# A change to a kernel

A Trainium2 kernel in raw Bass. Each change is traced through the code before it is run; then its result is given, and at the end why.

## The inputs

From the reference program:

~~~python
D_MODEL = 1024
BATCH = 1
SEQ = 512
DEPTH = 4
DEC_BATCH = 8
DEC_SEQ = 4
PAST_LEN = 1024
PAGE_SIZE = 128
N_MIXERS = 3
N_A = (DEPTH + 2) // 3
N_B = (DEPTH + 1) // 3
N_C = DEPTH // 3
DN_ALPHA = (2.0 * DEPTH) ** 0.25
DN_BETA = (8.0 * DEPTH) ** -0.25
EPS = 1e-5
CONV_W = 4
LRU_W = D_MODEL
LRU_BLOCKS = 16
LRU_BS = LRU_W // LRU_BLOCKS
LRU_C = 8.0
ATT_HEADS = 8
ATT_DH = D_MODEL // (2 * ATT_HEADS)
ATT_W = ATT_HEADS * 2 * ATT_DH
Q_BLOCK = 128
SSD_INNER = 2 * D_MODEL
SSD_HEADDIM = 64
SSD_HEADS = SSD_INNER // SSD_HEADDIM
SSD_GROUPS = 8
SSD_HPG = SSD_HEADS // SSD_GROUPS
SSD_STATE = 128
SSD_CONV_DIM = SSD_INNER + 2 * SSD_GROUPS * SSD_STATE
SSD_PROJ = SSD_INNER + SSD_CONV_DIM + SSD_HEADS
SSD_CHUNK = 128
POOL_NUM, POOL_DEN = 5, 4
kernel_name = 'hybrid_rglru_diffattn_ssd_decode_step'
~~~

The reference program's inputs, by name, type and shape:

~~~text
x_prompt: float32 [1, 512, 1024]
x_sample: float32 [8, 4, 1024]
cache_k: float32 [1, 80, 128, 8, 2, 64]
cache_v: float32 [1, 80, 128, 8, 128]
page_table: int32 [8, 8]
state_lru_conv: float32 [2, 8, 3, 1024]
state_lru_h: float32 [2, 8, 1024]
state_ssd_conv: float32 [1, 8, 3, 4096]
state_ssd_h: float32 [1, 8, 32, 64, 128]
ln_g: float32 [4, 1024]
ln_b: float32 [4, 1024]
a_in_w: float32 [2, 1024, 2048]
a_conv_w: float32 [2, 4, 1024]
a_conv_b: float32 [2, 1024]
a_gate_r_w: float32 [2, 16, 64, 64]
a_gate_r_b: float32 [2, 1024]
a_gate_i_w: float32 [2, 16, 64, 64]
a_gate_i_b: float32 [2, 1024]
a_lambda: float32 [2, 1024]
a_out_w: float32 [2, 1024, 1024]
b_in_w: float32 [1, 1024, 4096]
b_lambda: float32 [1, 4, 64]
b_subln_w: float32 [1, 128]
b_out_w: float32 [1, 1024, 1024]
c_in_w: float32 [1, 1024, 6176]
c_conv_w: float32 [1, 4, 4096]
c_conv_b: float32 [1, 4096]
c_dt_bias: float32 [1, 32]
c_a_log: float32 [1, 32]
c_d: float32 [1, 32]
c_norm_w: float32 [1, 2048]
c_out_w: float32 [1, 2048, 1024]
~~~

## The kernel

This version passes the check below. Parts that the changes do not touch are left out, as marked.

~~~python
import itertools
import math
from contextlib import ExitStack, contextmanager
import concourse.bass as bass
from concourse import mybir
F32 = mybir.dt.float32
F32R = mybir.dt.float32r
I32 = mybir.dt.int32
ALU = mybir.AluOpType
ACT = mybir.ActivationFunctionType
AX = mybir.AxisListType
P = 128
D = 1024
KT = D // P
SEQ, NB, DT = 512, 8, 4
NS = NB * DT
T = SEQ + NS
TAPS = 4
HIST = TAPS - 1
WIN = HIST + DT
UW = HIST + SEQ + NB * WIN
# ... lines 22 to 27 left out
QB = SEQ // P
CH = QB + 1
HEADS, DH = 8, 64
PAGES, PAGE = 8, 128
GROUPS, HPG, HD, STATE = 8, 4, 64, 128
SSDH = GROUPS * HPG
INNER = SSDH * HD
CT = INNER // P
CONV_C = INNER + 2 * GROUPS * STATE
NEG = -1e30
LAM_INIT = 0.8 - 0.6 * math.exp(-0.3)
HN = HIST + NB * HIST
AN = HN + 1 + NB
# ... lines 41 to 48 left out
        self.eng, self.sem, self.count = eng, sem, 0
# ... lines 50 to 57 left out
def allocate(nc, ctx):
# ... lines 59 to 67 left out
    with nc.sbuf_tensor("branch", [P, CT, T], F32) as k.out:
# ... lines 69 to 76 left out
    k.ident = sb("ident", [P, P])
    k.tri = sb("tri", [P, P])
    k.ones_d = sb("ones_d", [P, P])
# ... lines 80 to 89 left out
    names = """w_landed0 w_landed1 w_hi w_lo pe_slot p_evac0 p_evac1 s_evac x_ready x_tile
        rows_landed0 rows_landed1 rows_turned rows_read consts chain_act chain_dve chain_pool
        sp_in sp_out params x_split
        gw_landed  conv_done gates_done a_rest a_hist a_tails a_scan a_high a_in a_first a_row al_ready gi_ready q_in ti_ready t_ready rt_ready tg_ready
        tails_turned tails_read tails_out
        out_high ln_pair ln_shift ln_sub ln_sq ln_sum ln_sqs ln_mean ln_var ln_sd ln_inv ln_rows ln_z ln_norm ln_x
        table_in b_params b_consts lam_in lam_exp r_done r_read0 r_read1 s_done s_read x_done x_read
        q_made0 q_made1 k_made0 k_made1 v_made0 v_made1 qs_made p_made x_back k_landed0 k_landed1 v_landed0 v_landed1 tok_ready kv_out tgb_ready pm_ready w_ready sm_ready
# ... lines 98 to 104 stand in the diff
    for name in names:
        k.sem[name] = ctx.enter_context(nc.semaphore(name))
    return k
def load_slot(sp, k, s, par, rows):
    sp.wait_ge(k.sem["w_lo"], s)
    sp.dma_start(k.raw[par][:], rows.rearrange("(k p) n -> p k n", p=P)).then_inc(k.sem[f"w_landed{par}"], 16)
# ... lines 111 to 127 left out
def multiply_slot(pe, k, s, par, use, use_half, upar, mh, ml, between=None):
# ... lines 129 to 185 left out
def prologue_pool(pool, k, chain):
    sem = k.sem
    for t, v in ((k.ident, 0.0), (k.tri, 1.0), (k.ones_d, 1.0 / D), (k.eps, EPS), (k.gw, 0.0), (k.u, 0.0)):
        chain(pool.memset(t[:], v))
    chain(pool.affine_select(out=k.ident[:], in_=k.ident[:], compare_op=ALU.not_equal, fill=1.0,
# ... lines 191 to 194 left out
def prologue_tensor(pe, k, a):
    sem = k.sem
    pe.wait_ge(sem["consts"], 1)
    landed = [0, 0]
    for j, (_, _, n, parts) in enumerate(row_jobs(a)):
# ... lines 200 to 203 left out
        bank = (k.s, k.r)[j % 2]
        for i in range(KT):
            t = pe.transpose(bank[:, i // 4, (i % 4) * n:(i % 4) * n + n],
                             k.rows[j % 2][0:n, i * P:(i + 1) * P], k.ident[0:n, 0:n])
        t.then_inc(sem["rows_turned"], 1)
def prologue_vector(dve, k, a, chain):
    sem = k.sem
    dve.wait_ge(sem["consts"], 1)
    for j, (kind, c, n, _) in enumerate(row_jobs(a)):
        dve.wait_ge(sem["rows_turned"], j + 1)
        bank = (k.s, k.r)[j % 2]
# ... lines 215 to 218 left out
        if j == CH - 1:
# ... lines 220 to 248 left out
def prologue_scalar(act, k, a):
    split_high(act, k, 0, 0, 0)
    act.wait_ge(k.sem["rows_read"], CH)
    act.activation(k.xh[:], k.xT[:], ACT.Copy).then_inc(k.sem["x_split"], 1)
    softplus_scalar(act, k, k.spa[:, :, 0:2 * KT], 1)
def a_sync(sp, k, a, o, j, nxt):
    s0, sem = SLOT_A[j], k.sem
# ... lines 256 to 264 left out
    if 3 * j == k.last:
        for n, v in enumerate((a["ln_g"], a["ln_b"])):
            sp.dma_start(k.ygb[:, n, :], v[k.last:k.last + 1, :].broadcast_to([P, D])).then_inc(sem["y_params"], 16)
# ... lines 268 to 283 left out
def a_tensor(pe, k, j):
    s0, u0, sem = SLOT_A[j], USE_A[j], k.sem
# ... lines 286 to 326 left out
    for q in range(3):
        n = 3 if q < 2 else 2
        t = pe.transpose(k.x[0:n * AN, q * P:(q + 1) * P], k.tails[:, 3 * q:3 * q + n, :].rearrange("p i c -> p (i c)"), k.ident[:, :])
# ... lines 330 to 333 left out
def a_scalar(act, k, j, chain):
    s0, u0, sem = SLOT_A[j], USE_A[j], k.sem
    def split(at):
        split_high(act, k, s0 + at, (s0 + at) // 2, at % 2)
    def row(i):
# ... lines 339 to 342 left out
        bank = k.proj[:, 0]
        act.activation(k.u[:, HIST:HIST + HALF], k.proj_lo[:, 0:HALF], ACT.Copy).then_inc(sem["s_evac"], 1)
        act.activation(k.u[:, HIST + HALF:SROW], bank[:, 0:SEQ - HALF], ACT.Copy)
        act.activation(k.u_s[:, :, HIST:WIN], bank[:, SEQ - HALF:T - HALF].rearrange("p (b t) -> p b t", b=NB),
# ... lines 347 to 392 left out
    if j == 0:
        act.wait_ge(sem["rows_read"], CH + 2)
# ... lines 395 to 417 left out
def a_vector(dve, k, j, chain):
    s0, u0, sem = SLOT_A[j], USE_A[j], k.sem
    first = slice(SEQ, T, DT)
# ... lines 421 to 431 left out
    def convolution(i):
# ... lines 433 to 438 left out
        dve.scalar_tensor_tensor(k.cx[:, SEQ:T].rearrange("p (b t) -> p b t", b=NB), k.u_s[:, :, HIST:WIN], par[:, i, 3:4],
                                 k.conv_s[:, :, 0:DT], ALU.mult, ALU.add).then_inc(sem["conv_done"], 1)
# ... lines 441 to 449 left out
    def scan(i, following):
# ... lines 451 to 466 left out
        dve.tensor_copy(k.tails[:, i, HN:AN], h[:, SEQ - 1:T:DT])
# ... lines 468 to 493 left out
def a_pool(pool, k, j):
    s0, u0, sem = SLOT_A[j], USE_A[j], k.sem
    def low(at):
        split_low(pool, k, s0 + at, at % 2)
    def history(i):
        pool.wait_ge(sem["conv_done"], KT * j + i)
        pool.tensor_copy(k.u_s[:, :, 0:HIST], k.par_a[j][:, i, 8:32].rearrange("p (b t) -> p b t", b=NB)).then_inc(sem["a_hist"], 1)
    def tails(i):
        pool.wait_ge(sem["p_evac0"], u0 // 2 + i + 1)
        rows = k.u[:, UW - (NB + 1) * WIN:UW].rearrange("p (b t) -> p b t", t=WIN)[:, :, DT:WIN]
        pool.tensor_copy(k.tails[:, i, 0:HN].rearrange("p (b t) -> p b t", t=HIST), rows).then_inc(sem["a_tails"], 1)
    if j == 0:
        pool.wait_ge(sem["rows_read"], CH + 2)
# ... lines 507 to 521 left out
def tails_stores(sp, k, o, j):
    sp.wait_ge(k.sem["tails_read"], 2 * j + 2)
    outputs = ((o["lru_conv_prompt"][j, 0], 0, HIST), (o["lru_conv_sample"][j].rearrange("b k d -> (b k) d"), HIST, NB * HIST),
               (o["lru_h_prompt"][j], HN, 1), (o["lru_h_sample"][j], HN + 1, NB))
# ... lines 526 to 533 left out
PAIRS, DUOS = HEADS // 2, NB // 2
def b_slot_order():
    slots = []
    for i in range(PAIRS + 1):
        if i < PAIRS:
            slots += [(i, n, kind, 2 * i + n // 3) for n, kind in enumerate((Q, K, V) * 2)]
        if i:
            slots += [(i, (6 if i < PAIRS else 4) + h, G, 2 * i - 2 + h) for h in range(2)]
    return slots
# ... lines 543 to 556 left out
        self.before = (u, n - 1) if n and units else (v, 7) if n == 0 and carry else None
# ... lines 558 to 610 left out
def layer_b_buffers(k):
# ... lines 612 to 617 left out
    k.qs = [k.sb(f"q_sample{h}", [P, NB, 32]) for h in range(2)]
    k.ktok = k.sb("k_tok", [P, CH, 2, P])
    k.vtok = [k.sb(f"v_tok{j}", [P, CH, 2, P]) for j in range(2)]
# ... lines 621 to 638 left out
    k.qsel = k.sb("q_select", [NS, NB, 32])
    k.negs = k.sb("mask_s", [NS, NS])
    k.cp = k.sb("c_pattern", [P, 3, 4 * DT])
    k.cmat = k.sb("c_matrix", [P, 4 * DT])
# ... lines 643 to 645 left out
    k.table = k.sb("table", [1, NB * PAGES], I32)
# ... lines 647 to 649 left out
def b_sync(sp, k, a, o, nxt):
    sem, s0 = k.sem, SLOT_B
    sp.wait_ge(sem["tails_out"], TAILS_OUT)
    sp.dma_start(k.table[:], a["page_table"].rearrange("(o b) n -> o (b n)", o=1)).then_inc(sem["table_in"], 16)
    sp.dma_start(k.blam[:], a["b_lambda"].rearrange("o a d -> o (a d)").broadcast_to([P, 4 * DH])).then_inc(sem["b_params"], 16)
# ... lines 655 to 660 left out
        both = sp.alloc_register(f"pages{n}")
# ... lines 662 to 667 left out
        both, one = numbers[(n * PAGES + g) // 2], sp.alloc_register(f"page_used{next(uses)}")
# ... lines 669 to 725 left out
def b_pool(pool, k, chain):
    sem = k.sem
# ... lines 728 to 734 left out
    blocks = k.negs[:].rearrange("p (b t) -> p b t", b=NB)
    chain(pool.affine_select(out=blocks, in_=blocks, compare_op=ALU.is_ge, fill=NEG,
                             base=DT - 1, pattern=[[DT, NB], [0, DT]], channel_multiplier=-1))
    sel = k.qsel[:].rearrange("p b (c t) -> p b c t", t=DT)
    chain(pool.affine_select(out=sel, in_=sel, compare_op=ALU.not_equal, fill=1.0,
                             base=0, pattern=[[-DT, NB], [0, 8], [-1, DT]], channel_multiplier=1))
    for m in range(2):
        c = k.cp[:, m, :].rearrange("p (h b t) -> p h b t", h=2, b=2)
        step = pool.affine_select(out=c, in_=c, compare_op=ALU.not_equal, fill=1.0,
                                  base=-DT * m, pattern=[[-32, 2], [-64, 2], [-1, DT]], channel_multiplier=1)
# ... lines 745 to 748 left out
    pool.tensor_tensor(k.xT[:, 0:6, :], k.xh[:, 0:6, :], k.xl[:, 0:6, :], ALU.add).then_inc(sem["x_back"], 1)
    pool.wait_ge(sem["b_head"], PAIRS)
    pool.tensor_tensor(k.xT[:, 6:8, :], k.xh[:, 6:8, :], k.xl[:, 6:8, :], ALU.add).then_inc(sem["x_back"], 1)
    low_parts(pool, k, SLOT_B + 34, 7)
def b_tensor(pe, k):
    sem, s0, u0 = k.sem, SLOT_B, USE_B
# ... lines 755 to 769 left out
    def past_keys(u, n, half):
        pe.wait_ge(sem[f"k_landed{half}"], 64 * (8 * u + n) + 64)
        for q in (2 * half, 2 * half + 1):
            b_may_fill(pe, k, "r", "keys", u, n, q)
            for g in range(2):
                for h in range(2):
                    c = (2 * g + h) * P
                    t = pe.transpose(r_of(k, "keys", u, n, q)[:, c:c + P],
                                     k.kb[half][:, 2 * (q % 2) + g, h * P:(h + 1) * P], k.ident[:])
# ... lines 779 to 790 left out
    def prompt_weights(u, n):
# ... lines 792 to 794 left out
        for g in range(q + 1):
            t = pe.transpose(r_of(k, "weights", u, n)[:, g * P:(g + 1) * P], k.pp[:, 0, g * P:(g + 1) * P], k.ident[:])
# ... lines 797 to 837 left out
    def new_weights(u, d):
        b_may_fill(pe, k, "x", "turn", u, d)
        pe.transpose(k.x[0:NS, 0:P], k.ppn[:], k.ident[:]).then_inc(sem["x_done"], 1)
# ... lines 841 to 857 left out
    def duo_output(u, d):
# ... lines 859 to 861 left out
        pe.matmul(k.x[:, 0:4 * DT], k.vo[:], k.cmat[:], start=True, stop=True).then_inc(sem["x_done"], 1)
    def mean_squares(u, part):
        pe.wait_ge(sem["o_squared"], 2 * u + part + 1)
        b_may_fill(pe, k, "s", "norm", u, part)
        mm = pe.matmul(k.s[:, 0, :], k.ones_d[:], k.sq[0][:, 0, 0:SEQ], start=True, stop=True)
        if part:
            mm = pe.matmul(k.s[:, 1, 0:2 * NS], k.ones_d[:], k.sq[1][:, 0, 0:2 * NS], start=True, stop=True)
        mm.then_inc(sem["s_done"], 1)
    def tokens(i, slot):
        b_may_fill(pe, k, "r", "tokens", i, slot)
        out = r_of(k, "tokens", i, slot)
        if slot < 6:
            src = (k.kf[i % 2] if slot % 3 == K else k.vf)[slot // 3]
            pe.wait_ge(sem[f"k_made{slot // 3}" if slot % 3 == K else f"v_made{slot // 3}"], i + 1)
            for g in range(QB):
                t = pe.transpose(out[:, g * P:(g + 1) * P], src[:, g * P:(g + 1) * P], k.ident[:])
        else:
            for n, src in enumerate((*k.kf[i % 2], *k.vf)):
                t = pe.transpose(out[0:NS, n * P:(n + 1) * P], src[:, SEQ:T], k.ident[:])
        t.then_inc(sem["r_done"], 1)
    def out_part(n, high, heads):
        first, last = heads[0] == 0, heads[-1] == KT - 1
# ... lines 884 to 896 left out
        for i in heads:
# ... lines 898 to 954 left out
def b_scalar(act, k, chain):
    sem, s0, u0 = k.sem, SLOT_B, USE_B
# ... lines 957 to 980 left out
    def sample_queries(u):
        if u:
            b_filled(act, k, "x", "new", u - 1, DUOS - 1)
        for h in range(2):
            for m in range(2):
                lo = slice(64 * m, 64 * m + 64)
                step = copy(k.qs[h][lo, :, 4 * m:4 * m + 4], k.qf[u % 2][h][lo, SEQ:T].rearrange("p (b t) -> p b t", b=NB))
# ... lines 988 to 1051 left out
def b_vector(dve, k, chain):
    sem, s0, u0 = k.sem, SLOT_B, USE_B
# ... lines 1054 to 1109 left out
    def duo_output(u, d):
        b_filled(dve, k, "x", "out", u, d)
        dve.tensor_copy(k.ots[:, :, 2 * DT * d:2 * DT * d + 2 * DT], k.x[:, 0:4 * DT].rearrange("p (h c) -> p h c", h=2)
# ... lines 1113 to 1121 left out
    def maxima(u, n):
# ... lines 1123 to 1125 left out
        chain(dve.tensor_tensor(diagonal, diagonal, k.negq[:].unsqueeze(1).broadcast_to([P, 2, P]), ALU.add))
# ... lines 1127 to 1143 left out
    def normalise(u, part):
# ... lines 1145 to 1148 left out
        if part:
            heads = slice(2 * u, 2 * u + 2)
            pieces.append((k.ots[:], k.rsb[:, SEQ:SEQ + 2 * NS].rearrange("p (h t) -> p h t", h=2), k.gf[:, :, SEQ:T],
                           k.gh[:, heads, SEQ:T], k.gl[:, heads, SEQ:T]))
# ... lines 1153 to 1202 left out
    dve.wait_ge(sem["x_back"], 2)
    out_vector(dve, k, s0 + 32, u0 + 32, 1)
    ln_vector(dve, k, 1, chain)
def c_fill_order():
# ... lines 1207 to 1209 left out
    for i in range(GROUPS + 1):
        slots, units, u = i < GROUPS, i > 0, i - 1
        if units:
            fill("s", ("sums", u, 1))
            fill("r", ("scores", u, 1), ("update", u, 0))
            fill("x", *[("y", u, c) for c in range(CH)])
# ... lines 1216 to 1219 left out
        if slots:
# ... lines 1221 to 1224 left out
        elif slots:
            fill("s", ("totals", 0), ("totals", 1))
        if slots:
            fill("s", ("tokens", i, 1))
        if units:
            fill("r", ("old", u, 2), ("old", u, 3))
            fill("s", ("state", u, 0), ("state", u, 1))
            fill("r", ("state", u, 2), ("state", u, 3))
        if slots:
# ... lines 1234 to 1249 left out
def c_was_read(eng, k, bank, *key):
    n, banks = C_FILL[bank][key], C_BANKS[bank]
    eng.wait_ge(k.sem[f"c{bank}_read{n % banks}"], n // banks + 1)
def c_tile(g, n):
    return (CT + g, CT + GROUPS + g, 2 * g, 2 * g + 1)[n]
def lo_of(k, column=0):
    return k.proj_lo[:, HALF:2 * HALF] if column == 1 else k.proj_lo[:, 0:HALF]
def layer_c_buffers(k):
    k.st0 = k.sb("st0", [P, 2, NB, STATE])
    k.btok = k.sb("b_tok", [P, CH, STATE])
    k.xtok = [k.sb(f"x_tok{j}", [P, CH, 2 * P]) for j in range(2)]
    k.dt, k.adt, k.cs, k.dec = (k.sb(n, [P, CH, SSDH]) for n in ("dt", "adt", "cs", "dec"))
    k.edec = k.sb("edec", [P, QB, SSDH])
    k.decp = k.sb("decp", [P, 2 * GROUPS, NB])
    k.rowp = k.sb("row_params", [P, 3, SSDH])
    k.dsk = k.sb("d_skip", [P, CT])
    k.nw = k.sb("norm_w", [P, CT])
# ... lines 1267 to 1271 left out
    k.xdd = k.sb("xdd", [P, CH, 2 * P])
    k.wdt = k.xdd[:].rearrange("p c n -> p (c n)")[:, 0:KT * SSDH].rearrange("p (k n) -> p k n", n=SSDH)
    k.m = [k.sb(f"m{j}", [P, HPG, P]) for j in range(2)]
    k.e = [k.sb(f"e{j}", [P, HPG, P]) for j in range(2)]
    k.ht = k.sb("h_feat", [P, QB, 2 * P])
    k.hout = k.sb("h_out", [P, 2, P])
    k.acc = k.sb("acc", [P, T])
# ... lines 1279 to 1281 left out
    k.blk = k.sb("block_s", [P, NS])
# ... lines 1283 to 1286 left out
    k.rows_r = k.g[:, 14:16, :].rearrange("p i t -> p (i t)")[:, 0:2 * HPG * P].rearrange("p (a r t) -> p a r t", a=2, r=HPG)
    k.ctails = k.sb("c_tails", [P, CONV_C // P, HN])
    k.bm = k.sq[0].rearrange("p a t -> p (a t)")[:, 0:NB * STATE].rearrange("p (b n) -> p b n", b=NB)
    def old_states(place):
        return place.rearrange("p a t -> p (a t)")[:, 0:4 * 4 * P].rearrange("p (n q c) -> p n q c", n=4, q=4)
    k.hts = [old_states(k.xT[:, 0:4, :])] * (GROUPS - 1) + [old_states(k.feat[0][:])]
def c_cols(g, n):
    return [INNER * 2 + P * g, INNER * 2 + GROUPS * STATE + P * g, INNER + 2 * P * g, INNER + 2 * P * g + P,
# ... lines 1295 to 1298 left out
def c_sync(sp, k, a, o, nxt):
    sem, s0, w, ow = k.sem, SLOT_C, a["c_in_w"][0], a["c_out_w"][0]
# ... lines 1301 to 1303 left out
    for n, v in enumerate((a["c_dt_bias"], a["c_a_log"], a["c_d"])):
        sp.dma_start(k.rowp[:, n, :], v.broadcast_to([P, SSDH])).then_inc(sem["c_params"], 16)
# ... lines 1306 to 1320 left out
    for i in range(GROUPS):
# ... lines 1322 to 1336 left out
    store_states(GROUPS - 2)
    load_states(GROUPS - 1)
    out_slot(3)
    store_prompt_state(sp, k, hp, GROUPS - 1)
    store_states(GROUPS - 1)
# ... lines 1342 to 1346 left out
    for r in range(4):
        src = k.rows[1][HN * r:HN * r + HN, :].rearrange("n (u p) -> n u p", p=P)
        sp.dma_start(cp[:, :, r, :], src[0:HIST]).then_inc(sem["ctails_out"], 16)
        sp.dma_start(cs[:, :, r, :], src[HIST:HN]).then_inc(sem["ctails_out"], 16)
# ... lines 1351 to 1357 left out
def c_pool(pool, k, chain):
    sem = k.sem
    pool.wait_ge(sem["b_head"], PAIRS)
    pool.wait_ge(sem["kv_out"], 256)
    for t, v in ((k.negc, 0.0), (k.negcs, 0.0), (k.tris, 1.0), (k.blk, 1.0)):
# ... lines 1363 to 1365 left out
    for t, fill in ((k.negcs, NEG), (k.tris, 0.0)):
        v = t[:].rearrange("p (b t) -> p b t", b=NB)
        chain(pool.affine_select(out=v, in_=v, compare_op=ALU.is_ge, fill=fill, base=0,
                                 pattern=[[-DT, NB], [0, DT]], channel_multiplier=1))
        chain(pool.affine_select(out=t[:], in_=t[:], compare_op=ALU.is_ge, fill=fill, base=0,
                                 pattern=[[1, NS]], channel_multiplier=-1))
    for q in range(4):
        v = k.blk[NS * q:NS * q + NS, :].rearrange("p (b t) -> p b t", b=NB)
        chain(pool.affine_select(out=v, in_=v, compare_op=ALU.is_ge, fill=0.0, base=0,
                                 pattern=[[-DT, NB], [0, DT]], channel_multiplier=1))
        chain(pool.affine_select(out=v, in_=v, compare_op=ALU.is_ge, fill=0.0, base=DT - 1,
                                 pattern=[[DT, NB], [0, DT]], channel_multiplier=-1))
# ... lines 1378 to 1384 left out
    pool.memset(k.acc[:], 0.0).then_inc(sem["c_consts"], 1)
    def squares(u):
        for j in range(2):
            pool.wait_ge(sem["g_squared"], 2 * u + j + 1)
            pool.tensor_tensor(k.acc[:], k.acc[:], k.sq[1][:, j, :], ALU.add).then_inc(sem["acc_added"], 1)
            pool.wait_ge(sem["acc_added"], 2 * u + j + 1)
# ... lines 1391 to 1394 left out
    pool.wait_ge(sem["cx_done"], C_FILL["x"]["y", GROUPS - 2, QB] + 1)
    for i in range(4):
        step = pool.tensor_tensor(k.xT[:, i, :], k.xh[:, i, :], k.xl[:, i, :], ALU.add)
    step.then_inc(sem["x_back"], 1)
# ... lines 1399 to 1403 left out
    step.then_inc(sem["g_low"], 1)
    squares(GROUPS - 2)
    split_low(pool, k, SLOT_C + 50, 0)
    squares(GROUPS - 1)
    low_parts(pool, k, SLOT_C + 51, 14)
def c_tensor(pe, k):
    sem, s0, u0 = k.sem, SLOT_C, USE_C
    pe.wait_ge(sem["c_consts"], 1)
    def slot_part(at, high, par, upar, use, m, first=True, last=True, column=0, final=False):
# ... lines 1413 to 1439 left out
    def totals():
# ... lines 1441 to 1454 left out
        pe.matmul(out[:, 0:P], k.ones_d[:], prompt, start=True, stop=True)
        for q in range(4):
            pe.matmul(out[NS * q:NS * q + NS, P:P + SSDH], k.blk[0:NS, :], sample, start=True, stop=True)
        for q in range(2 * GROUPS):
            at = P + SSDH + NB * q
            for h in range(2):
                mm = pe.matmul(out[HD * h:HD * h + HD, at:at + NB], k.adt[0:NS, QB, 2 * q + h:2 * q + h + 1].broadcast_to([NS, HD]),
                               k.blk[0:NS, 0:NS:DT], start=True, stop=True)
        mm.then_inc(sem["cs_done"], 1)
    def sums(g, c):
# ... lines 1465 to 1468 left out
        if c < QB:
            pe.wait_ge(sem["block_rows"], g + 1)
            mm = pe.matmul(out, k.half_r[:, c % 2:c % 2 + 1].broadcast_to([P, P]), k.rows_r[:, c // 2].rearrange("p r t -> p (r t)"),
                           start=True, stop=True)
        else:
            for r in range(HPG):
                head = HPG * g + r
                mm = pe.matmul(out[:, r * n:(r + 1) * n], k.adt[0:n, c, head:head + 1].broadcast_to([n, P]), k.tris[:],
# ... lines 1477 to 1482 left out
    def update(g, half):
        if half == 0:
            pe.wait_ge(sem["xdd_ready"], g + 1)
# ... lines 1486 to 1493 left out
    def outputs(g, c):
        c_was_read(pe, k, "r", "scores", g, c)
        if c:
            pe.wait_ge(sem["y_in"], QB * g + c)
            c_was_read(pe, k, "r", "update", g, c // 2)
        bank = c_out(k, "x", "y", g, c)
        c_may_fill(pe, k, "x", "y", g, c)
        for r in range(HPG):
# ... lines 1502 to 1504 left out
        for r in range(HPG):
# ... lines 1506 to 1510 left out
    def prompt_state(g):
        c_was_read(pe, k, "r", "update", g, 1)
        c_may_fill(pe, k, "r", "hout", g)
        for j in range(2):
            t = pe.transpose(c_out(k, "r", "hout", g)[:, j * P:j * P + P], k.ht[:, QB - 1, j * P:(j + 1) * P], k.ident[:])
        t.then_inc(sem["cr_done"], 1)
    def old_states(g, n):
# ... lines 1518 to 1521 left out
        for b in range(2):
            for j in range(2):
                t = pe.transpose(out[:, (2 * b + j) * P:(2 * b + j + 1) * P], k.st0[:, j, 2 * n + b, :], k.ident[:])
        t.then_inc(sem["cr_done"], 1)
    def sample_outputs(g):
        c_was_read(pe, k, "r", "scores", g, QB)
        pe.wait_ge(sem["y_in"], QB * g + QB)
        c_may_fill(pe, k, "x", "y", g, QB)
        bank = c_out(k, "x", "y", g, QB)
        for r in range(HPG):
# ... lines 1532 to 1534 left out
        for n in range(4):
            c_was_read(pe, k, "r", "old", g, n)
            for b in range(2):
                for r in range(HPG):
                    rows, at = head(r)
                    t = (2 * n + b) * DT
# ... lines 1541 to 1550 stand in the diff
                      start=True, stop=True).then_inc(sem[f"c{bank}_done"], 1)
    def tokens(g, n):
        src = k.feat[g % 2][:, (0, 2, 3)[n], :]
        pe.wait_ge(sem["feat_ready"], 4 * g + (1, 3, 4)[n])
        c_may_fill(pe, k, "s", "tokens", g, n)
        for c in range(QB):
            t = pe.transpose(c_out(k, "s", "tokens", g, n)[:, c * P:(c + 1) * P], src[:, c * P:(c + 1) * P], k.ident[:])
        t.then_inc(sem["cs_done"], 1)
    def sample_tokens(g):
        c_may_fill(pe, k, "r", "samples", g)
        for n, f in enumerate((0, 2, 3)):
            for q in range(4):
                t = pe.matmul(c_out(k, "r", "samples", g)[NS * q:NS * q + NS, n * P:(n + 1) * P],
                              k.feat[g % 2][:, f, SEQ:T], k.ident[:], start=True, stop=True)
        t.then_inc(sem["cr_done"], 1)
    def within(i, u, n):
        if 1 <= n <= QB:
            outputs(u, n - 1)
        if n == 4:
# ... lines 1570 to 1577 stand in the diff
        if units and n == 0:
            sums(u, 1)
            update(u, 0)
        if units and n == 1:
            update(u, 1)
            sums(u, 2)
        if n == 2:
            if units:
                sums(u, 3)
            if slots:
                tokens(i, 0)
        if n == 3:
            if units:
                sums(u, QB)
                prompt_state(u)
            elif slots:
                totals()
        if n == 4:
            if slots:
                tokens(i, 1)
# ... lines 1598 to 1603 stand in the diff
            sums(i, 0)
    x = k.xh, k.xl
    g = [(k.xh, k.gh), (k.xl, k.gl)]
    for i in range(GROUPS):
        units = i > 0
        for n in range(6):
# ... lines 1610 to 1621 left out
                      final=n == 2 * KT - 1)
    u = GROUPS - 1
    for n in range(6):
        within(GROUPS, u, n)
        after(GROUPS, u, n, False, True)
        if n == 3:
# ... lines 1628 to 1636 stand in the diff
    t.then_inc(sem["ctails_turned"], 1)
    pe.wait_ge(sem["g_split"], 2)
# ... lines 1639 to 1644 stand in the diff
def c_scalar(act, k, chain):
    sem, s0, u0 = k.sem, SLOT_C, USE_C
    act.wait_ge(sem["c_consts"], 1)
    act.wait_ge(sem["c_taps"], 1)
    act.activation(k.half_r[:], k.halves[:], ACT.Copy)
    def split(at):
        split_high(act, k, s0 + at, (s0 + at) // 2, at % 2)
    def row(g, n):
        at, par, tile = 6 * g + n, n % 2, c_tile(g, n)
        await_slot(act, k, s0 + at)
        act.wait_ge(sem["c_conv"], 4 * g + n)
        bank = k.proj[:, par]
        act.activation(k.u[:, HIST:HIST + HALF], lo_of(k), ACT.Copy).then_inc(sem["s_evac"], 1)
        act.activation(k.u[:, HIST + HALF:SROW], bank[:, 0:SEQ - HALF], ACT.Copy)
        act.activation(k.u_s[:, :, HIST:WIN], bank[:, SEQ - HALF:T - HALF].rearrange("p (b t) -> p b t", b=NB), ACT.Copy)
        chain(act.activation(k.u_s[:, :, 0:HIST], k.par_c[:, tile, 5:29].rearrange("p (b t) -> p b t", b=NB), ACT.Copy))
        act.activation(k.conv[:], k.u[:, 0:CW], ACT.Identity, scale=k.par_c[:, tile, 0:1],
                       bias=k.par_c[:, tile, 4:5]).then_inc(sem["row_ready"], 1)
        at = SEQ - HALF - HIST
        act.activation(k.ctails[:, tile, :].rearrange("p (b t) -> p b t", t=HIST),
                       bank[:, at:at + (NB + 1) * DT].rearrange("p (b t) -> p b t", t=DT)[:, :, 0:HIST],
                       ACT.Copy).then_inc(sem[f"p_evac{par}"], 1)
    def feature(g, n):
        act.wait_ge(sem["c_conv"], 4 * g + n + 1)
        act.activation(k.th[:], k.cc[:], ACT.Tanh).then_inc(sem["c_tanh"], 1)
    def gate(g, n):
# ... lines 1671 to 1678 left out
        act.activation(k.th[:, HALF:T], k.proj[:, n % 2, 0:T - HALF], ACT.Tanh, scale=0.5).then_inc(sem["c_tanh"], 1)
    def differences(g, c):
        n = P if c < QB else NS
        act.wait_ge(sem["dm_ready"], CH * g + c + 1)
        act.activation(k.m[c % 2][0:n, :, 0:n], k.m[c % 2][0:n, :, 0:n], ACT.Exp).then_inc(sem["dm_exp"], 1)
        if c:
            act.activation(k.e[c % 2][:, :, 0:n], c_out(k, "s", "sums", g, c)[:, 0:HPG * n].rearrange("p (r l) -> p r l", r=HPG),
                           ACT.Exp).then_inc(c_read(k, "s", "sums", g, c), 1)
    def first_state(g):
        c_filled(act, k, "r", "update", g, 0)
        act.activation(k.ht[:, 0, :], c_out(k, "r", "update", g, 0)[:, 0:2 * P], ACT.Copy).then_inc(sem["h_first"], 1)
    def prompt_state(g):
# ... lines 1691 to 1694 left out
        c_was_read(act, k, "r", "hout", g)
# ... lines 1696 to 1710 left out
    def branch(g):
        for j in range(2):
            t = k.feat[g % 2][:, 2 + j, :]
            act.wait_ge(sem["g_made"], 2 * g + j + 1)
            act.wait_ge(sem["acc_added"], 2 * g)
            if g == GROUPS - 2:
                act.wait_ge(sem["block_rows"], GROUPS)
            if g == GROUPS - 1:
                c_filled(act, k, "s", "sums", g, QB - 1)
            act.activation(k.sq[1][:, j, :], t, ACT.Square).then_inc(sem["g_squared"], 1)
            act.activation(k.out[:, 2 * g + j, :], t, ACT.Copy, scale=k.nw[:, 2 * g + j:2 * g + j + 1]).then_inc(sem["g_ready"], 1)
    def totals():
        act.wait_ge(sem["dec_in"], 1)
        out = c_out(k, "s", "totals", 1)
        act.activation(k.dec[:], k.dec[:], ACT.Exp).then_inc(sem["dt_made"], 1)
# ... lines 1726 to 1728 left out
    def block_rows(g):
# ... lines 1730 to 1733 left out
        for r in range(HPG):
            head = HPG * g + r
            step = act.activation(k.rows_r[:, :, r, :], k.cum, ACT.Copy, scale=k.pick[:, head:head + 1])
        step.then_inc(sem["block_rows"], 1)
    def high_parts(at, lo, hi):
        act.activation((k.xh, k.xl)[at][:, lo:hi, :], k.out[:, KT * at + lo:KT * at + hi, :], ACT.Copy).then_inc(sem["g_high"], 1)
    def stage(i, u, slots, units):
        for n in range(6):
            if n == 0:
# ... lines 1743 to 1745 left out
                    sample_tokens(i - 1)
                if units:
                    differences(u, 0)
                if slots and units:
                    split(6 * i + 1)
                if u > 0:
                    branch(u - 1)
                if not slots:
                    split(49)
                    act.wait_ge(sem["x_back"], 3)
                    for lo in (0, 4):
                        act.wait_ge(sem["g_ready"], lo + 4)
                        high_parts(0, lo, lo + 4)
            elif n < 5:
                if slots:
                    row(i, n - 1)
                    split(6 * i + n + 1)
                if units:
                    differences(u, n)
                    if n == 1:
                        first_state(u)
                    if n == 4:
                        prompt_state(u)
                if slots and n == 3:
                    tokens(i, 0)
                if slots:
                    feature(i, n - 1)
                if slots and units and n == 3:
                    block_rows(i)
                if not units and n == 2:
                    act.wait_ge(sem["c_params"], 64)
                    act.activation(k.rowp[:, 1, :], k.rowp[:, 1, :], ACT.Exp).then_inc(sem["a_exp"], 1)
                    softplus_scalar(act, k, k.spa[:], 2)
                if units and n == 4:
                    old_states(u, 0)
                    old_states(u, 1)
                    if not slots:
                        act.wait_ge(sem["g_ready"], CT - 2)
                        high_parts(1, 0, KT - 2)
            else:
                if slots:
                    gate(i, 4)
                    split(6 * i + 6)
                    if not units:
                        totals()
                        block_rows(0)
                    tokens(i, 1)
                if units:
                    old_states(u, 2)
                    old_states(u, 3)
    for i in range(GROUPS + 1):
        stage(i, i - 1, i < GROUPS, i > 0)
    split(50)
    branch(GROUPS - 1)
    act.wait_ge(sem["g_ready"], CT)
    high_parts(1, KT - 2, KT)
    split(51)
    act.wait_ge(sem["ms_done"], 1)
    chain(act.activation(k.rs[:, 0:SEQ], k.s[:, 0, :], ACT.Sqrt, bias=k.eps[:], scale=D / INNER))
    act.activation(k.rs[:, SEQ:T], k.s[:, 1, 0:NS], ACT.Sqrt, bias=k.eps[:], scale=D / INNER).then_inc(sem["c_rms"], 1)
# ... lines 1806 to 1813 left out
def c_vector(dve, k, chain):
    sem, s0, u0 = k.sem, SLOT_C, USE_C
# ... lines 1816 to 1819 left out
    def time_steps():
# ... lines 1821 to 1825 left out
        chain(dve.tensor_tensor(k.dt[:], k.x[:, 0:CH * SSDH].rearrange("p (c h) -> p c h", c=CH),
                                k.rowp[:, 0:1, :].broadcast_to([P, CH, SSDH]), ALU.add))
# ... lines 1828 to 1832 left out
        dve.tensor_tensor(k.adt[:], k.dt[:], k.rowp[:, 1:2, :].broadcast_to([P, CH, SSDH]), ALU.mult).then_inc(sem["adt_ready"], 1)
    def totals():
        c_filled(dve, k, "s", "totals", 0)
        low, high = (c_out(k, "s", "totals", n) for n in range(2))
        chain(dve.tensor_copy(k.cs[:].rearrange("p c h -> p (c h)"), low[:, 0:CH * SSDH]))
# ... lines 1838 to 1846 left out
        chain(dve.scalar_tensor_tensor(k.dec[:, 0:QB], high[:, 0:P].rearrange("p (c h) -> p c h", c=QB), float(D), k.cs[:, 0:QB],
                                       ALU.mult, ALU.subtract))
        dve.tensor_tensor(k.dec[:, QB], high[:, P:P + SSDH], k.cs[:, QB], ALU.subtract).then_inc(sem["dec_in"], 1)
        dve.wait_ge(sem["dt_made"], 1)
        chain(dve.tensor_tensor(k.dec[:], k.dec[:], k.dt[:], ALU.mult))
    def convolution(g, n):
        tile = c_tile(g, n)
        dve.wait_ge(sem["row_ready"], 4 * g + n + 1)
# ... lines 1855 to 1858 left out
        dve.scalar_tensor_tensor(k.cc[:, SEQ:T].rearrange("p (b t) -> p b t", b=NB), k.u_s[:, :, HIST:WIN], w,
                                 k.conv_s[:, :, 0:DT], ALU.mult, ALU.add).then_inc(sem["c_conv"], 1)
    def feature(g, n):
        dve.wait_ge(sem["c_tanh"], 6 * g + n + 1)
        if n == 2 and g >= 2:
            dve.wait_ge(sem["g_ready"], 2 * (g - 2) + 2)
        dve.scalar_tensor_tensor(k.feat[g % 2][:, n, :], k.th[:], 1.0, k.cc[:], ALU.add, ALU.mult).then_inc(sem["feat_ready"], 1)
    def gate(g, n):
        dve.wait_ge(sem["c_tanh"], 6 * g + n + 1)
# ... lines 1868 to 1870 left out
    def differences(g, c):
# ... lines 1872 to 1878 left out
        for r in range(HPG):
            head = HPG * g + r
            step = dve.scalar_tensor_tensor(k.m[c % 2][0:n, r, 0:n], out[0:n, r * n:r * n + n], k.cs[0:n, c, head:head + 1],
                                            mask[:], ALU.subtract, ALU.add)
        step.then_inc(sem["dm_ready"], 1)
        if c == 0:
            dve.wait_ge(sem["dm_ready"], CH * g + 1)
            dve.sem_inc(c_read(k, "s", "sums", g, 0), 1)
    def weights(g, c):
        n = P if c < QB else NS
        dve.wait_ge(sem["dm_exp"], CH * g + c + 1)
        c_filled(dve, k, "r", "scores", g, c)
        scores = c_out(k, "r", "scores", g, c)[0:n, 0:n]
        for r in range(HPG):
            head = HPG * g + r
# ... lines 1894 to 1896 left out
        if c:
            c_was_read(dve, k, "s", "sums", g, c)
            e = k.e[c % 2][:, :, 0:n]
            dve.tensor_tensor(e, e, k.feat[g % 2][:, 1:2, c * P:c * P + n].broadcast_to([P, HPG, n]),
# ... lines 1901 to 1909 left out
    def state(g, c):
        half = c // 2
        if c == 1:
            dve.wait_ge(sem["h_first"], g + 1)
        c_filled(dve, k, "r", "update", g, half)
        out = c_out(k, "r", "update", g, half)
        for r in range(HPG):
            head, cols = HPG * g + r, slice(HD * r, HD * r + HD)
            step = dve.scalar_tensor_tensor(k.ht[:, c, cols], k.ht[:, c - 1, cols], k.edec[:, c, head:head + 1],
                                            out[:, c % 2 * 2 * P:][:, cols], ALU.mult, ALU.add)
        if c % 2:
            step.then_inc(c_read(k, "r", "update", g, half), 1)
            c_was_read(dve, k, "r", "update", g, half)
        else:
            chain(step)
    def decayed(g):
        c_was_read(dve, k, "s", "tokens", g, 2)
# ... lines 1927 to 1935 stand in the diff
            c_filled(dve, k, bank, "state", g, q)
            out = c_out(k, bank, "state", g, q)
            for b in range(4):
                at = half * 4 + b
                h = k.st0[:, j, at, :]
                step = dve.scalar_tensor_tensor(h, h, k.decp[:, 2 * g + j, at:at + 1], out[:, b * P:(b + 1) * P], ALU.mult, ALU.add)
            step.then_inc(c_read(k, bank, "state", g, q), 1)
        results(g, QB)
        c_was_read(dve, k, "r", "state", g, 3)
        dve.sem_inc(sem["st_ready"], 1)
        c_was_read(dve, k, "x", "y", g, QB)
        for j in range(2):
            t = k.feat[g % 2][:, 2 + j, :]
            dve.scalar_tensor_tensor(t, t, 0.5, k.sz[g % 2][j][:], ALU.mult, ALU.mult).then_inc(sem["g_made"], 1)
    def stage(i, u, slots, units):
        for n in range(6):
            if n == 0:
                if i:
                    gate(i - 1, 5)
# ... lines 1955 to 1960 stand in the diff
                if slots:
                    convolution(i, n - 1)
                if units:
                    if n == 1:
                        state(u, 1)
                    if n == 2:
                        state(u, 2)
                        state(u, 3)
                    weights(u, n)
                    results(u, n - 1)
                if slots:
# ... lines 1972 to 1974 left out
            else:
                if slots:
                    gate(i, 4)
                if slots and not units:
# ... lines 1979 to 1981 left out
                if slots:
                    differences(i, 0)
    def branch_low(n, lo, hi):
        dve.wait_ge(sem["g_high"], n)
        chain(dve.tensor_tensor(k.g[:, KT + lo:KT + hi, :], k.out[:, KT + lo:KT + hi, :], k.xl[:, lo:hi, :], ALU.subtract))
        dve.sem_inc(sem["g_split"], 1)
    for i in range(GROUPS + 1):
        stage(i, i - 1, i < GROUPS, i > 0)
    branch_low(3, 0, KT - 2)
    branch_low(4, KT - 2, KT)
    dve.wait_ge(sem["ctails_turned"], 1)
    dve.tensor_copy(k.rows[1][0:4 * HN, :].rearrange("p (b c) -> p b c", b=2), k.r[0:4 * HN]).then_inc(sem["ctails_read"], 1)
    dve.wait_ge(sem["c_rms"], 1)
# ... lines 1995 to 2020 left out
def out_sync(sp, k, s, w, lo, hi):
    for i in range(lo, hi):
# ... lines 2023 to 2026 left out
def ln_shift(pe, k, layer):
    sem = k.sem
# ... lines 2029 to 2033 left out
    elif layer == 2:
        pe.wait_ge(sem["c_rms"], 1)
# ... lines 2036 to 2038 left out
    pe.matmul(k.s[:, 0, :], k.ones_d[:], k.xsum[:, 0:SEQ], start=True, stop=True)
    pe.matmul(k.r[:, 0, 0:NS], k.ones_d[:], k.xsum[:, SEQ:T], start=True, stop=True).then_inc(sem["ln_shift"], 1)
def out_tensor(pe, k, s, u, layer, first=1):
    last, sem = layer == k.last, k.sem
    def turn(m):
        if last:
            pe.wait_ge(sem["ln_sub"], (KT + 1) * layer + m + 1)
            turn_tile(pe, k, m, range(CH))
# ... lines 2047 to 2059 left out
def turn_tile(pe, k, m, chunks):
    if m:
        pe.wait_ge(k.sem["y_copied"], m)
    for c in chunks:
        if c < QB:
            t = pe.transpose(k.s[:, 1, c * P:(c + 1) * P], k.xT[:, m, c * P:(c + 1) * P], k.ident[:])
        else:
            t = pe.transpose(k.r[0:NS, 1, 0:P], k.xT[:, m, SEQ:T], k.ident[:])
    t.then_inc(k.sem["y_turned"], 1)
def ln_tensor(pe, k, layer):
    sem, last, each = k.sem, layer == k.last, KT * layer
# ... lines 2071 to 2077 left out
    def by_token(c):
        for n, t in enumerate(sums):
            at = CH * n + c
            if c < QB:
                mm = pe.matmul(k.x[:, at:at + 1], t[:, c * P:(c + 1) * P], k.ones_d[:, 0:1], start=True, stop=True)
            elif not last:
                mm = pe.matmul(k.x[:, at:at + 1], t[:, T - P:T], k.ones_d[:, 0:1], start=True, stop=True)
            else:
                for q in range(4):
                    mm = pe.matmul(k.x[NS * q:NS * q + NS, at:at + 1], t[:, SEQ:T], k.ones_d[:, 0:1], start=True, stop=True)
        return mm
    for part, chunks, cols in ((1, (2, 3, 4), slice(HALF, SEQ)), (2, (0, 1), slice(0, HALF))):
# ... lines 2090 to 2093 left out
        if not last:
            mm = pe.matmul(k.s[:, 1, cols], k.ones_d[:], k.xsum[:, cols], start=True, stop=True)
            if part == 1:
                mm = pe.matmul(k.r[:, 1, 0:NS], k.ones_d[:], k.xsum[:, SEQ:T], start=True, stop=True)
    mm.then_inc(sem["ln_mean"], 1)
    if last:
        turn_tile(pe, k, KT - 1, range(CH))
        return
    pe.wait_ge(sem["ln_inv"], layer + 1)
    for c in range(QB):
        pe.matmul(k.s[:, 0, c * P:(c + 1) * P], k.lns[:, 15 + c:16 + c].broadcast_to([P, P]), k.ident[:], start=True, stop=True)
    at = P - NS
    pe.matmul(k.r[:, 0, 0:NS], k.lns[at:P, 15 + QB:16 + QB].broadcast_to([NS, P]), k.ident[at:P, at:P],
# ... lines 2107 to 2136 left out
    sem = k.sem
# ... lines 2138 to 2157 left out
def add_squares(dve, k, layer, n, m, cols):
    acc, sq = k.sqsum[layer], k.sq[0]
# ... lines 2160 to 2162 left out
    first = sq[:, 0, cols] if m == 1 else acc[:, cols]
    dve.tensor_tensor(acc[:, cols], first, sq[:, m % 2, cols], ALU.add).then_inc(k.sem["ln_sqs"], 1)
# ... lines 2165 to 2189 left out
        for earlier in range(known - 1):
# ... lines 2191 to 2215 left out
def ln_vector(dve, k, layer, chain):
    sem, last = k.sem, layer == k.last
    mean, square = k.x[:, 0:CH], k.x[:, CH:2 * CH]
    def less_mean(j):
        x = k.xT[:, 2 * j:2 * j + 2, :]
        dve.tensor_tensor(x[:, :, 0:SEQ], x[:, :, 0:SEQ], k.s[:, 1:2, :].broadcast_to([P, 2, SEQ]), ALU.subtract)
        dve.tensor_tensor(x[:, :, SEQ:T], x[:, :, SEQ:T], k.r[:, 1:2, 0:NS].broadcast_to([P, 2, NS]),
# ... lines 2223 to 2242 left out
    chain(dve.tensor_copy(k.lns[:, 0:CH], mean))
    chain(dve.tensor_tensor(k.lns[:, 5:10], k.lns[:, 0:CH], k.lns[:, 0:CH], ALU.mult))
# ... lines 2245 to 2254 left out
    if last:
        dve.wait_ge(sem["ln_inv"], layer + 1)
        y_rows(0, True)
        for c in range(1, CH):
# ... lines 2259 to 2272 left out
def y_sync(sp, k, o):
    for c in range(CH):
# ... lines 2275 to 2278 left out
def layer_a_buffers(k):
# ... lines 2280 to 2284 left out
    k.h0a = k.sb("h0a", [P, NB])
    k.tails_sb = k.sb("tails_sb", [P, 3 * P])
    k.tails = k.sb("tails", [P, KT, AN])
    k.ytok = k.sb("y_tok", [P, CH, D])
    k.ygb = k.sb("y_params", [P, 2, D])
def conv_buffers(k):
    k.u = k.sb("u", [P, UW])
    k.u_s = k.u[:, SROW:UW].rearrange("p (b t) -> p b t", b=NB)
    conv = k.sb("conv", [P, UW])
    k.conv_s = conv[:, SROW:UW].rearrange("p (b t) -> p b t", b=NB)
# ... lines 2295 to 2301 left out
def build(nc, a, o):
    with ExitStack() as ctx:
# ... lines 2304 to 2308 left out
        k.spa = k.rs[:, 0:3 * CH * SSDH].rearrange("p (a n) -> p a n", a=3)
# ... lines 2310 to 2382 left out
~~~

## The check

Each version is built for the chip and then run in the instruction-level simulator with its race detector on. The run must end, and the outputs must be finite and agree with the reference within bounds. A version can fail by a data race, a semaphore race, a deadlock, NaN or inf, wrong values, a read of memory that it has not written, or a refusal by the build. The simulator fills memory that was never written with NaN and refuses most reads of bytes that still belong to an earlier tile.

## Change 1, to the kernel above

~~~diff
--- before.py
+++ after.py
@@ -98,7 +98,7 @@
         c_ready o_squared b_head
         cum_ready block_rows c_params c_taps c_consts dt_raw adt_ready a_exp dec_in dt_made st_landed st_ready st_out hout_ready hp_out
         g_squared g_made g_ready g_high g_split acc_added ctails_turned ctails_read ctails_out y_in feat_ready
-        ms_done c_rms c_x c_conv c_tanh dm_ready dm_exp row_ready xdd_ready h_first g_low
+        ms_done c_rms c_x c_conv c_tanh dm_ready dm_exp row_ready xdd_ready bm_ready h_first g_low
         cs_done cs_read0 cs_read1 cr_done cr_read0 cr_read1 cx_done cx_read0
         y_turned y_copied y_params y_made y_out""".split()
     k.sem = {}
@@ -1541,10 +1541,12 @@
                     mm = pe.matmul(bank[rows, at + t:at + t + DT], k.hts[g][:, n, 2 * b + r // 2, rows],
                                    k.e[QB % 2][:, r, t:t + DT], start=False, stop=n == 3 and b == 1, skip_group_check=True)
         mm.then_inc(sem["cx_done"], 1)
-    def new_states(g):
-        for q in range(4):
+    def new_states(g, j):
+        if j == 0:
+            pe.wait_ge(sem["bm_ready"], g + 1)
+        for q in (2 * j, 2 * j + 1):
             c_may_fill(pe, k, "s" if q < 2 else "r", "state", g, q)
-        for q in range(4):
+        for q in (2 * j, 2 * j + 1):
             rows, j, half = slice(NS * q, NS * q + NS), q // 2, q % 2
             bank = "s" if q < 2 else "r"
             pe.matmul(c_out(k, bank, "state", g, q), k.xdd[rows, QB, j * P:j * P + P], k.bm[rows, 4 * half:4 * half + 4, :],
@@ -1570,8 +1572,8 @@
             old_states(u, 0)
             old_states(u, 1)
         if n == 5:
+            new_states(u, 1)
             sample_outputs(u)
-            new_states(u)
     def after(i, u, n, slots, units):
         if not units and n == 1:
             time_steps()
@@ -1598,6 +1600,7 @@
             if units:
                 old_states(u, 2)
                 old_states(u, 3)
+                new_states(u, 0)
         if slots and n == 5:
             tokens(i, 2)
             sample_tokens(i)
@@ -1628,9 +1631,6 @@
             pe.wait_ge(sem["g_low"], 1)
             column_part(0, 0, 0)
     column_part(1, 1, 0)
-    pe.wait_ge(sem["acc_added"], 2 * GROUPS)
-    pe.matmul(k.s[:, 0, :], k.ones_d[:], k.acc[:, 0:SEQ], start=True, stop=True)
-    pe.matmul(k.s[:, 1, 0:NS], k.ones_d[:], k.acc[:, SEQ:T], start=True, stop=True).then_inc(sem["ms_done"], 1)
     for v in range(8):
         t = pe.transpose(k.r[0:4 * HN, v // 4, (v % 4) * P:(v % 4) * P + P],
                          k.ctails[:, 4 * v:4 * v + 4, :].rearrange("p i c -> p (i c)"), k.ident[:])
@@ -1639,6 +1639,10 @@
     for n, (m, half) in enumerate(c_out_slots()):
         if n >= 2:
             column_part(n, m, half)
+        if n == 2:
+            pe.wait_ge(sem["acc_added"], 2 * GROUPS)
+            pe.matmul(k.s[:, 0, :], k.ones_d[:], k.acc[:, 0:SEQ], start=True, stop=True)
+            pe.matmul(k.s[:, 1, 0:NS], k.ones_d[:], k.acc[:, SEQ:T], start=True, stop=True).then_inc(sem["ms_done"], 1)
         if n == 4:
             ln_shift(pe, k, 2)
     ln_tensor(pe, k, 2)
@@ -1927,9 +1931,10 @@
         c_was_read(dve, k, "r", "samples", g)
         heads = slice(HPG * g, HPG * g + HPG)
         dve.tensor_tensor(k.xdd[:].rearrange("p c (r q) -> p c r q", r=HPG), k.xtok[g % 2][:].rearrange("p c (r q) -> p c r q", r=HPG),
-                          k.dec[:, :, heads].unsqueeze(3).broadcast_to([P, CH, HPG, HD]), ALU.mult)
+                          k.dec[:, :, heads].unsqueeze(3).broadcast_to([P, CH, HPG, HD]), ALU.mult).then_inc(sem["xdd_ready"], 1)
+    def by_sample(g):
         dve.tensor_tensor(k.bm, k.btok[:, QB:CH, :].broadcast_to([P, NB, STATE]),
-                          k.blk[:, 0:NS:DT].unsqueeze(2).broadcast_to([P, NB, STATE]), ALU.mult).then_inc(sem["xdd_ready"], 1)
+                          k.blk[:, 0:NS:DT].unsqueeze(2).broadcast_to([P, NB, STATE]), ALU.mult).then_inc(sem["bm_ready"], 1)
     def finish(g):
         for q in range(4):
             bank, j, half = "s" if q < 2 else "r", q // 2, q % 2
@@ -1955,6 +1960,7 @@
                 if units:
                     decayed(u)
                     weights(u, 0)
+                    by_sample(u)
             elif n < 5:
                 if units:
                     differences(u, n)
~~~

### Trace

**Step 1. The hunks in order.**
- Names: semaphore `bm_ready` is added.
- `new_states(g)` becomes `new_states(g, j)`, with a `bm_ready` wait when `j == 0`. It covers PSUM `s` for q = 0, 1 and `r` for q = 2, 3, and reads `k.xdd` and `k.bm`.
- `within`, n == 5: `new_states(u, 1)` now comes before `sample_outputs(u)`.
- `after`, n == 4: `new_states(u, 0)` is appended after `old_states(u, 3)`.
- Layer C tail on the tensor queue: the `acc_added` wait and the two mean-square matmuls into `k.s` leave the place before the eight `k.ctails` transposes into `k.r`. They reappear after `column_part(2, ...)`.
- `decayed`: the `xdd_ready` increment moves to the xdd product. The `k.bm` product becomes `by_sample(g)` and increments `bm_ready`.
- Vector stage, n == 0: `by_sample(u)` follows `weights(u, 0)`.

**Step 2. The shadowed `j`.** Does `rows, j, half = ..., q // 2, q % 2` disturb the loop? The tuple `(2 * j, 2 * j + 1)` is built before the body runs. For j = 0, q is 0, 1 and q // 2 is 0; for j = 1, q is 2, 3 and q // 2 is 1. The rebinding gives the same value.

**Step 3. `bm_ready` counts.** One increment per group comes from `by_sample`, all on the vector queue; the wait is `g + 1`. Group 0 waits for 1 and group 7 for 8. `new_states(u, 1)` has no wait of its own, but the tensor queue has passed `new_states(u, 0)` by then. `update` keeps `xdd_ready, g + 1`, still one increment per group and now on the xdd product itself. The printed reader of `k.bm` is `new_states`, and the body of `update` is partly left out.

**Step 4. Overwriting `k.bm`.** Could `by_sample(u + 1)` overwrite `k.bm` under `new_states(u)`? `finish(u)` passes `c_filled(dve, k, bank, "state", g, q)` for all four q. The n == 0 branch of the vector stage is printed whole and does not call it; a call at n == 5, in left-out lines, precedes the next stage's n == 0. `by_sample` also runs later than the old product did, so the margin has grown.

**Step 5. Fill order and waiting cycles.** `c_fill_order` has `s`: tokens(i,1), state 0, state 1; and `r`: old 2, old 3, state 2, state 3. The tensor queue now issues tokens(i,1), old 2, old 3, state 0, state 1, then at n == 5 state 2, state 3, so each bank pair keeps its order.

With two banks, state 1 waits for the read of tokens(i,1), which the scalar queue does at n == 5 after `gate(i, 4)` and `split(6 * i + 6)`. `gate(i, 4)` needs input slot 4, already issued. The split has parity 0, whose previous slot 6i + 4 is also issued. In stage 8 there is no tokens fill, and state 1 waits for sums(7,4), read in `differences(7, 4)`, which needs nothing later on the tensor queue. State 2 and state 3 need old 2 and old 3 read by the scalar queue, and those reads do not depend on `sample_outputs(u)` of the same group. No cycle is visible.

**Step 6. The moved mean squares: a cycle with the columns?** The scalar queue waits for `ms_done` before `c_rms`, and the vector queue waits for `c_rms` before the rest of its tail. Does column_part 2 need column 0 evacuated first? The printed calls are (0, 0, 0) and (1, 1, 0), and the `g_split` wait for the second contraction half comes before n = 2. That suggests n = 2 continues an open column rather than starting a third. `c_out_slots` is left out, so this is likely but not proved. `ln_shift` at n == 4 waits for `c_rms` before it refills `k.s`, which covers that bank.

**Step 7. What the removed wait protected.** The old wait was `acc_added >= 2 * GROUPS`, that is 16. The sixteenth increment comes from `squares(7)` on the Pool queue, after `g_squared >= 16`. That comes from `branch(7)` on the scalar queue, after `g_made >= 16`. The last `g_made` increments come from `finish(7)` on the vector queue, after `c_was_read(dve, k, "r", "state", g, 3)`. So the old wait also proved that both `r` banks of group 7's states had been read. The next instructions on the tensor queue are transposes to `k.r[0:4 * HN, v // 4, ...]`, for v = 0..7, in banks 0 and 1 of `k.r`.

**Step 8. Is anything left that orders them?** The tail is printed without a gap from `pe.wait_ge(sem["g_low"], 1)` through `column_part(0, 0, 0)`, `column_part(1, 1, 0)` and the transpose loop. The loop has no wait, and no `c_may_fill`.

The tensor queue's last visible waits are these:
- `new_states(7, 1)` waits for old 2 and old 3 to be read, so that it may write states 2 and 3.
- `sample_outputs(7)` waits for scores, `y_in`, the read of the previous `y` fill and the old-state reads. All of these come from work before `finish(7)` reads states 2 and 3.
- `column_part(1, 1, 0)` uses the first contraction half. Its inputs come from `high_parts(0, ...)` after `g_ready` 4 and 8, and from `split(49)` at n == 0 of stage 8, all before group 7 finishes. Its body is left out, but those inputs need nothing from `finish(7)`.

`g_split >= 2` would imply `branch(7)`, through `high_parts(1, KT - 2, KT)`, but it stands after the transposes.

**Step 9. The conflict.** `finish(7)` for q = 2 and 3 runs `scalar_tensor_tensor(h, h, ..., out[:, b * P:(b + 1) * P], ...)`, reading all 128 partitions of both `r` banks. The transposes write partitions 0 to 4 * HN - 1 of those banks: HN = 3 + 24 = 27, so 108 partitions, all four quadrants. Could the long `sample_outputs(7)` and column part cover it? Elapsed time is not an order; between two engines only a semaphore makes one. The Trainium skill's PSUM page says engines must be guarded by bank and quadrant, since the hardware neither arbitrates nor stalls when TensorE writes where VectorE reads.

**Step 10. The other side of the move.** The `ms` matmuls into `k.s` still follow `acc_added >= 16`, so state 0 and state 1 are read by then. `ctails_turned` still orders the copy out of `k.r` after the transposes.

**Step 11. Weighing.** The split of `new_states` and `bm_ready` looks sound. Moving the `acc_added` wait past the `k.ctails` transposes leaves the writes to `k.r` unordered with `finish(7)`'s reads of states 2 and 3. No printed wait replaces it, so the race detector is expected to report a data race on those PSUM banks. A cycle through `c_rms` is the weaker alternative.

Verdict before the run: it fails with a data race (chance of passing: 8 in 100).

### Result

The version failed with a data race.

~~~text
PsumBankConflict: PSUM bank conflict (core 0): PE WRITE(r) and the earlier DVE READ(r) both use PSUM bank 5, partitions 0-31, and nothing orders them: the earlier instruction is DVE instruction #1860 and engine PE is only synchronized with DVE instructions through #1848.
Prior Instruction I-24881 : DVE TensorScalarPtr out=[dt.float32@st0_set+1408:[[2048, 128], [1, 128]]] in=[dt.float32@st0_set+1408:[[2048, 128], [1, 128]], dt.float32@decp_set+123:[[128, 128], [1, 1]], dt.float32@r_set+384:[[1024, 128], [1, 128]]] op0=AluOpType.mult reverse0=False op1=AluOpType.add reverse1=False apply_transpose=False is_tensor_scalar_addr=False is_scalar_tensor_tensor=True is_tensor_tensor_scan=False negate_second_output=False  update:S[cr_read0]++1
Current Instruction I-16702 :  PE Matmult out=[dt.float32@r_set:[[1024, 108], [1, 128]]] in=[dt.float32@ident_set:[[128, 128], [1, 128]], dt.float32@c_tails_set:[[864, 128], [1, 108]]] start_tensor_calc=True stop_tensor_calc=True is_transpose=True tile_size=(128, 128) tile_position=(0, 0) 
~~~

## Trying a fix

Step 9's conflict, with steps 7 and 8. Offset `decp_set+123` is 15 * 8 + 3, so g = 7, j = 1; `r_set+384` with `cr_read0` is state 2, b = 3. The writer is the v = 0 transpose. Both `r` banks need their reads awaited first.

~~~diff
--- before.py
+++ after.py
@@ -1632,4 +1632,6 @@
             column_part(0, 0, 0)
     column_part(1, 1, 0)
+    for q in (2, 3):
+        c_was_read(pe, k, "r", "state", GROUPS - 1, q)
     for v in range(8):
         t = pe.transpose(k.r[0:4 * HN, v // 4, (v % 4) * P:(v % 4) * P + P],
~~~

The tensor queue now awaits `finish(7)`'s last read of each `r` bank before the transposes; the mean squares stay moved. Both fills were issued earlier, and the removed `acc_added` wait already implied these reads at this place, so no new cycle should arise. The remaining risk is a fault the race hid, such as `column_part(2, ...)` needing an evacuation behind `c_rms`; step 6's reading makes that unlikely. Chance of passing: 87 in 100.

The patched version failed with a data race.

~~~text
RaceCondition: Single-core race (core 0)
WRITE(sq1) without proper synchronization with prior op READ(sq1) which is Pool instruction #557, but this WRITE is only synchronized with Pool instructions through #552.
Prior Instruction I-6222 :  PL TensorTensor wait:S[g_squared]>=15 out=[dt.float32@acc_set:[[544, 128], [1, 544]]] in=[dt.float32@acc_set:[[544, 128], [1, 544]], dt.float32@sq1_set:[[1088, 128], [1, 544]]] op=AluOpType.add  update:S[acc_added]++1
Current Instruction I-24906 : DVE TensorCopy wait:S[ctails_turned]>=1 out=[dt.float32@sq1_set:[[1088, 108], [1, 1024]]] in=[dt.float32@r_set:[[1024, 108], [1, 1024]]]  update:S[ctails_read]++1
~~~

### A second try, on top of the first

The PSUM conflict is gone; a second fault that it hid now shows. Pool's add waiting for `g_squared` 15 is `squares(7)`, j = 0: it reads columns 0 to 543 of `sq1`. The vector queue's copy into `k.rows[1]` writes 1024 columns of the same `sq1` buffer after `ctails_turned` alone, so j = 1's columns, 544 to 1087, are hit too. The moved `acc_added` wait used to stand before the transposes, so `ctails_turned` implied both adds. The waits on `r` states imply only `finish(7)`'s state reads, which precede its `g_made` increments and thus `squares(7)`. The copy needs `acc_added` 16. A wait on the vector queue just before it supplies that and leaves the tensor queue's order and the moved mean squares alone.

~~~diff
--- before.py
+++ after.py
@@ -1998,4 +1998,5 @@
     branch_low(3, 0, KT - 2)
     branch_low(4, KT - 2, KT)
+    dve.wait_ge(sem["acc_added"], 2 * GROUPS)
     dve.wait_ge(sem["ctails_turned"], 1)
     dve.tensor_copy(k.rows[1][0:4 * HN, :].rearrange("p (b c) -> p b c", b=2), k.r[0:4 * HN]).then_inc(sem["ctails_read"], 1)
~~~

All 16 adds now precede the copy, so both halves of `sq1` are free. The passing version held the copy behind the same count through `ctails_turned`, and its tensor queue reached that count before any `column_part(2, ...)`; Pool's adds therefore need nothing later, and no cycle should arise. What else the old wait ordered in left-out lines stays the main risk, along with `column_part(2, ...)` now running before the mean squares. Chance of passing: 86 in 100.

The patched version passed the check.

The runs confirm both faults: the first patch ended the `k.r` conflict, and the `acc_added` wait then ended the race on `sq1`; the patched version was not run on a chip. It cures both. The q = 2 and q = 3 waits were not tested singly. Of "544 to 1087, are hit too", the 1024-column copy reaches only 544 to 1023.

## Why change 1 failed

The Trainium skill's PSUM page gives the deciding rule: two engines' accesses to one bank and quadrant must be guarded. Before the change, the `acc_added` wait ahead of the transposes guarded these.

The second fault falls under the same idea in SBUF: before one engine overwrites bytes, a semaphore must show that another engine's reads of them have ended. The same wait gave the vector queue's copy that order at second hand, through `ctails_turned`.

A chip is exposed too: an overlap in PSUM raises `PSUM_COLLISION` with wrong data, and an early transpose overwrites unread state. An early copy would likewise put tail rows where Pool has squares still to add. How often the timing meets is not run.

The trace in hindsight. The forecast was right. Step 7 decided it, by tracing what the removed `acc_added` wait of 16 had proved; steps 8 and 9 found no replacement and counted 4 * 27 = 108 partitions, which the message prints. But the list was one entry short: step 7 named `squares(7)` as the source of the sixteenth increment without asking who overwrites what it reads. Step 10 followed the copy out of `k.r` by its source alone; its destination held the second fault.

Step 4's place for `finish`, step 5's slots already issued, step 6's "continues an open column" and step 8's inputs of `column_part` rest on left-out lines. The first result closes the last: the checker finds nothing that orders the pair. The patched version keeps the mean squares after `column_part(2, ...)` and passes, so the `c_rms` cycle that steps 6 and 11 left open does not occur there. It also keeps the `new_states` split and `bm_ready`.

To carry over. When a semaphore wait is moved later on a queue, list every later instruction it used to cover, including ones unrelated to its named purpose and ones on other queues that it reached through a second semaphore. Check each PSUM bank they use, and the SBUF bytes they read or write, for conflicting accesses by other engines that only that wait ordered.
